# A change to a kernel

A Trainium2 kernel in raw Bass. Each change is traced through the code before it is run; then its result is given, and at the end why.

## The inputs

From the reference program:

~~~python
D_MODEL = 1024
BATCH = 1
SEQ = 128
DEPTH = 2
DEC_BATCH = 1
DEC_SEQ = 512
PAST_LEN = 128
GRID_W = 64
N_MIXERS = 2
N_CONV_LAYERS = (DEPTH + 1) // 2
N_SSD_LAYERS = DEPTH // 2
CONV_K = 31
SSM_INNER = 2 * D_MODEL
SSM_HEAD_DIM = 64
SSM_HEADS = SSM_INNER // SSM_HEAD_DIM
SSM_GROUPS = 4
HEADS_PER_GROUP = SSM_HEADS // SSM_GROUPS
D_STATE = 128
SSM_CONV_K = 5
SSM_CONV_DIM = SSM_INNER + 2 * SSM_GROUPS * D_STATE
SSM_IN_DIM = SSM_INNER + SSM_CONV_DIM + 2 * SSM_HEADS
SSD_CHUNK = 128
N_EXPERTS = 16
EXPERT_FF = D_MODEL
EC_CAPACITY_FACTOR = 2
ALPHA = (2 * DEPTH) ** 0.25
BETA = (8 * DEPTH) ** -0.25
LN_EPS = 1e-5
kernel_name = "hybrid_conv_ssd_ecmoe_diffusion_step"
~~~

The reference program's inputs, by name, type and shape:

~~~text
x_prompt: float32 [1, 128, 1024]
x_sample: float32 [1, 512, 1024]
state_ssd: float32 [1, 1, 2, 32, 64, 128]
c: float32 [1, 1024]
c_ctx: float32 [1024]
ada_w: float32 [2, 1024, 6144]
ada_b: float32 [2, 6144]
ln_mix_g: float32 [2, 1024]
ln_mix_b: float32 [2, 1024]
ln_ffn_g: float32 [2, 1024]
ln_ffn_b: float32 [2, 1024]
conv_pw1_w: float32 [1, 1024, 2048]
conv_pw1_b: float32 [1, 2048]
conv_dw_w: float32 [1, 31, 1024]
conv_dw_b: float32 [1, 1024]
conv_ln_g: float32 [1, 1024]
conv_ln_b: float32 [1, 1024]
conv_pw2_w: float32 [1, 1024, 1024]
conv_pw2_b: float32 [1, 1024]
ssd_in_w: float32 [1, 1024, 5184]
ssd_conv_w: float32 [1, 5, 3072]
ssd_conv_b: float32 [1, 3072]
ssd_dt_bias: float32 [1, 2, 32]
ssd_a_log: float32 [1, 2, 32]
ssd_d_skip: float32 [1, 32]
ssd_norm_w: float32 [1, 2048]
ssd_out_w: float32 [1, 2048, 1024]
router_w: float32 [2, 1024, 16]
moe_w_gate: float32 [2, 16, 1024, 1024]
moe_w_up: float32 [2, 16, 1024, 1024]
moe_w_down: float32 [2, 16, 1024, 1024]
~~~

## The kernel

This version passes the check below. Parts that the changes do not touch are left out, as marked.

~~~python
from contextlib import ExitStack
import numpy as np
import concourse.bass as bass
from concourse import mybir
F32 = mybir.dt.float32
F32R = mybir.dt.float32r
ALU = mybir.AluOpType
ACT = mybir.ActivationFunctionType
AX = mybir.AxisListType
P = 128
D = 1024
KC = D // P
NS = 4
NT = 5
TOK = NT * P
# ... lines 16 to 24 left out
EXPERTS = 16
# ... lines 26 to 29 left out
GC = 512
HEADS = 32
HG = 8
HD = 64
STAPS = 5
R = 3
UNIT = KC * 512
HALF = UNIT // 2
# ... lines 38 to 49 left out
U_SSD = U_MOE0 + 6 * EXPERTS
U_MOE1 = U_SSD + 4 * GROUPS
# ... lines 52 to 54 left out
for _name, _k in (("ada_b", 96), ("pw1_b", 16), ("dw_w", KC * TAPS), ("dw_b", KC), ("cln_g", KC), ("cln_b", KC),
                  ("sc_w", 24 * STAPS), ("sc_b", 24), ("norm_w", 16), ("cond", KC * 2)):
# ... lines 57 to 61 left out
def scan_tasks():
    back = [(1, c, 1, int(c > 0)) for c in range(NS - 1, -1, -1)] + [(1, NS, 0, 1)]
    fwd = [(0, c, 1, int(c < NS - 1)) for c in range(NS)] + [(0, NS, 0, 1)]
    out, last, noff, nst = [], [0, 0], 0, 0
    for task in (x for both in zip(back, fwd) for x in both):
        dr, _, off, stt = task
        out.append(task + (noff, nst, last[dr]))
# ... lines 69 to 79 left out
    def sync(self, but=0):
        self.eng.wait_ge(self.sem, self.off + self.n - but)
def build(nc, w_stream, x_in, params, consts, router, w_dt, ln_rows, pw2_b, ssd_rows, state_in, y_out, state_out):
    ctx = ExitStack()
    with ctx:
        def sb(name, shape):
            return ctx.enter_context(nc.sbuf_tensor(name, shape, F32))
# ... lines 87 to 93 stand in the diff
        par = sb("par", [P, NCOLS])
        mT = sb("mT", [P, DEPTH, 48, 2])
        csil = sb("csil", [P, KC, 2])
        gate_bc = sb("gate_bc", [P, 2, D])
        ln_gb = sb("ln_gb", [P, 2, D])
        wr = sb("wr", [P, DEPTH, KC, EXPERTS])
        st = sb("st", [P, NT, 2, 6])
        mv = sb("mv", [P, NT, 2])
        rst = sb("rst", [P, NT])
        nmean = sb("nmean", [P, 2, NT])
        tmp = sb("tmp", [P, 2, 512])
        SCR = 23472
        scr_at = (nc.sbuf_base + 31) // 32 * 32
        scr = sb("scr", [P, SCR])
        at = {"conv": 0, "moe": 0, "ssd": 0}
        def take(stage, *shape):
            n = int(np.prod(shape))
            o = at[stage]
            at[stage] = o + n
            assert at[stage] <= SCR, (stage, at[stage])
            v = scr[:, o:o + n]
            if len(shape) == 2:
                return v.rearrange("p (a b) -> p a b", b=shape[1])
            if len(shape) == 3:
                return v.rearrange("p (a b c) -> p a b c", b=shape[1], c=shape[2])
            return v
        def take_r(name, stage, *shape):
            o = (at[stage] + 7) // 8 * 8
            at[stage] = o + int(np.prod(shape))
            assert at[stage] <= SCR, (stage, at[stage])
            return nc.alloc_sbuf_tensor_at(name, [P, *shape], F32R, offset=scr_at + 4 * o)
        upad = take("conv", KC, ROWS, PITCH)
        v = take("conv", KC, TOK)
        sig = take("conv", KC, TOK)
        pconv = take("conv", 2, TOK)
        sq = take("conv", 2, TOK)
        rstd = take("conv", TOK)
        pwb = take("conv", D)
# ... lines 132 to 135 left out
        psel = take("moe", NS, 2, CAP_S)
# ... lines 137 to 140 left out
        mark = at["moe"]
        affT = take("moe", TOK)
        work = take("moe", TOK)
        pos = take("moe", TOK)
# ... lines 145 to 147 left out
        at["moe"] = mark
        out_s = [take_r(f"out_s_{n}", "moe", D) for n in "hl"]
        out_p = [take_r(f"out_p_{n}", "moe", D) for n in "hl"]
        PT = take_r("PT", "moe", SAMPLE)
        PT_p = take_r("PT_p", "moe", P)
        xin_h = take_r("xin_h", "moe", 2, KC, SLOTS)
        xin_l = take_r("xin_l", "moe", 2, KC, SLOTS)
        hidT_h = take_r("hidT_h", "moe", KC, SLOTS)
        hidT_l = take_r("hidT_l", "moe", KC, SLOTS)
        w_h = [take_r(f"w_h{i}", "moe", 4, 512) for i in range(NB)]
# ... lines 158 to 163 stand in the diff
        BT = take("ssd", TOK)
        CT = take("ssd", TOK)
        dt = take("ssd", NT, 64)
        da = take("ssd", NT, 64)
        Ex = take("ssd", NT, 192)
        wst = take("ssd", NT, 64)
        srow = take("ssd", 160)
# ... lines 171 to 181 stand in the diff
        at["ssd"] = mark
        aM = take("ssd", 4, 512)
        Em = take("ssd", 4, 512)
# ... lines 185 to 197 stand in the diff
        m_le, m_ge = cst[:, C_LE:C_LE + P], cst[:, C_GE:C_GE + P]
        m_gt, m_lt = cst[:, C_GT:C_GT + P], cst[:, C_LT:C_LT + P]
        ones, mean_w = cst[:, C_ONE:C_ONE + P], cst[:, C_MEAN:C_MEAN + P]
        iota = cst[:, C_IOTA:C_IOTA + CAP_S]
        def par_v(name, *shape):
# ... lines 203 to 206 left out
        pw1_b = par_v("pw1_b")
        dw_w = par_v("dw_w", TAPS)
        dw_b = par_v("dw_b")
        cln_g, cln_b = par_v("cln_g"), par_v("cln_b")
        sc_w, sc_b = par_v("sc_w", STAPS), par_v("sc_b")
# ... lines 212 to 218 stand in the diff
            logits_mm lg_ready exp_ready aff_ready aff_tr posm_ready pos_tr psel_ready acol_ready out_split gather_mm xin_ready
            high_ready low_dve low_pool xsplit gated gu_mm silu_ready hid_ready hidT_tr hidT_ready down_mm down_out pt_tr pt_ready comb_mm comb_added
            dtr_mm dt_a dt_b dt_c da_ready cum_mm ex_ready cproj_mm raw_ready cconv_ready xf_ready xtr_mm xs_a xs_v
            z_mm z_silu y_z rms_a rms_b y_normed ytr_mm yT_ready out_mm out_added cb_mm cbm_ready y_init
            aM_ready seg_mm exp_m m_ready xd_ready yd_mm yd_added xw_ready off_mm off_added st_mm prev_ready
# ... lines 224 to 237 left out
        def glu(c, eng, step, gated, n_gated):
            i = (c // 4) * 8 + 4 + c % 4
            step.eng.wait_ge(s["glu_a"], i + 1)
            step(eng.tensor_tensor(upad[:, c, 0:8, HALO:HALO + GRID_W], upad[:, c, 0:8, HALO:HALO + GRID_W],
                                   sig[:, c, 0:SAMPLE].rearrange("p (r w) -> p r w", w=GRID_W), ALU.mult))
            step(eng.tensor_tensor(upad[:, c, 8, HALO:PITCH], upad[:, c, 8, HALO:PITCH],
                                   sig[:, c, SAMPLE:SAMPLE + PITCH - HALO], ALU.mult))
            step.sync()
            eng.tensor_tensor(upad[:, c, 9, 0:PITCH - HALO], upad[:, c, 9, 0:PITCH - HALO],
                              sig[:, c, SAMPLE + GRID_W - HALO:TOK], ALU.mult).then_inc(gated, 1)
# ... lines 248 to 251 left out
        def _(sp):
            sp.dma_start(par[:, :], params).then_inc(s["par_loaded"], 16)
            for j in range(R):
                sp.dma_start(ring[j][:, :], w_stream[j]).then_inc(landed[j], 16)
                if j == 0:
                    sp.dma_start(cst[:, :], consts).then_inc(s["cst_loaded"], 16)
            sp.dma_start(X[:, :, :], x_in).then_inc(s["x_loaded"], 16)
            def used(u):
# ... lines 260 to 267 left out
                if U_SSD <= u < U_MOE1:
                    g, k = (u - U_SSD) // 4, (u - U_SSD) % 4
                    return ((s["cproj_mm"], 6 * g + 2), (s["cproj_mm"], 6 * g + 6), (s["z_mm"], NT * (g + 1)),
                            (s["out_mm"], 2 * NT * (g + 1)))[k]
# ... lines 272 to 279 left out
            def load(u, p=0):
# ... lines 281 to 283 left out
                sp.dma_start(ring[j][:, 0:w], w_stream[p * 12 + u, :, 0:w]).then_inc(landed[j], 16)
# ... lines 285 to 300 left out
        def _(pe):
            def unit_wait(u0, k, p=0):
                j = (u0 + k) % R
                pe.wait_ge(landed[j], 16 * ((u0 + k) // R + 1) + p * (16 * 12 // R))
                return ring[j][:, :].rearrange("p (k n) -> p k n", n=512)
            def ada(L, u0):
# ... lines 307 to 312 left out
                for u in range(12):
# ... lines 314 to 320 left out
                    if u:
                        if L == 0 and u == 1:
                            pe.wait_ge(s["cst_loaded"], 16)
# ... lines 324 to 328 left out
            def build_hT(b, behind=None):
                if b == 0:
                    pe.wait_ge(s["x_loaded"], 16)
# ... lines 332 to 378 left out
            for i, k in enumerate(CONV_ORDER[:5] + list(CONV_POOL) + CONV_ORDER[5:]):
                if k in CONV_ORDER:
                    pe.wait_ge(s["conv_ready"], CONV_ORDER.index(k) + 1)
                else:
                    pe.wait_ge(s["conv_pool"], CONV_POOL.index(k) + 1)
# ... lines 384 to 392 left out
            pe.wait_ge(s["pwb_loaded"], 16)
# ... lines 394 to 502 left out
            def moe(L, u0):
                b = 2 * L + 1
                pe.wait_ge(s["wr_loaded"], 16)
# ... lines 506 to 512 left out
                pe.wait_ge(s["lgT_ready"], L + 1)
# ... lines 514 to 516 left out
                ins.then_inc(s["logits_tr"], 1)
# ... lines 518 to 540 left out
            pe.wait_ge(s["ssdp_loaded"], 32)
# ... lines 542 to 573 left out
            for g in range(GROUPS):
# ... lines 575 to 578 left out
                pe.wait_ge(landed[j0], 16 * (u0 // R + 1))
# ... lines 580 to 628 left out
                def ydiag(i):
# ... lines 630 to 632 left out
                    pe.wait_ge(s["m_ready"], 2 * n + 2)
# ... lines 634 to 649 left out
                for i, (dr, c, off, stt, noff, nst, prev) in enumerate(scan_tasks()):
                    noff += 8 * g
                    nst += 8 * g
                    if off:
# ... lines 654 to 657 left out
                        pe.wait_ge(s["state_loaded"], 32 * (g + 1))
                        if prev:
                            pe.wait_ge(s["prev_ready"], 8 * g + prev)
                        pe.matmul(bank[4 + noff % 2][:, :], CT[:, c * P:(c + 1) * P], prevS[:, dr, :],
                                  start=True, stop=True).then_inc(s["off_mm"], 1)
                    if stt:
                        pe.wait_ge(s["xw_ready"], nst + 1)
                        if nst % 8 < 2:
                            pe.wait_ge(s["z_silu"], NT * g + 2 + nst % 8)
                        else:
                            pe.wait_ge(s["prev_ready"], nst - 1)
                        pe.matmul(bank[6 + nst % 2][:, :], Btok[:, c, :], xw[:, nst % 2, :], start=True, stop=True)\
                          .then_inc(s["st_mm"], 1)
                    if i < KC:
                        if i == 0:
                            pe.wait_ge(s["exp_m"], 20 * (g + 1))
                        z_part(g, 3, i, w_z)
                for k in range(KC):
# ... lines 676 to 704 stand in the diff
        def _(act):
            step = Steps(act, s["act_step"])
            A = nc.scalar.activation
            def ada(L):
                def bias_cols(u):
# ... lines 710 to 712 left out
                    for i in range(4):
                        c = 4 * u + i
                        A(mT[:, L, c, :], bank[6 + u % 2][:, 2 * i:2 * i + 2], ACT.Identity,
                          bias=ada_bT[:, 48 * L + c:48 * L + c + 1]).then_inc(s["mT_ready"], 1)
                for u in range(12):
# ... lines 718 to 720 left out
                    A(mrow[0:2, u % 2, :], bank[4 + u % 2][0:2, :], ACT.Copy).then_inc(s["mrow_ready"], 1)
# ... lines 722 to 724 left out
            def hT_evac(b):
                L, sh = b // 2, shift_part(b)
                act.wait_ge(s["mT_ready"], 48 * (L + 1))
                for k in range(KC):
                    act.wait_ge(s["hT_tr"], 8 * b + k + 1)
                    A(hT[:, k, 0:SAMPLE], bank[k % 2][:, :], ACT.Identity, bias=mT[:, L, sh + k, 0:1],
                      scale=mT[:, L, sh + 8 + k, 0:1]).then_inc(s["hTs_ready"], 1)
            def gate_evac(b, b0=4):
                for i in range(4):
                    act.wait_ge(s["gate_mm"], 4 * b + i + 1)
                    A(gate_bc[:, i // 2, (i % 2) * 512:(i % 2 + 1) * 512], bank[b0 + i][:, :], ACT.Copy)\
                        .then_inc(s["gate_ready"], 1)
            def normalise(b):
                for t in range(NT):
                    act.wait_ge(s["ln_stat"], NT * b + t + 1)
                    r = rst[:, t:t + 1]
                    step(A(r, r, ACT.Sqrt))
                    step.sync()
                    step(A(nmean[:, 1, t:t + 1], nmean[:, 0, t:t + 1], ACT.Copy, scale=r))
                    step.sync()
                    A(X[:, t, :], X[:, t, :], ACT.Identity, bias=nmean[:, 1, t:t + 1], scale=r)\
                        .then_inc(s["ln_normed"], 1)
            act.wait_ge(s["par_loaded"], 16)
            A(csil[:, :, :].rearrange("p a b -> p (a b)"), cond, ACT.Silu).then_inc(s["cond_ready"], 1)
# ... lines 749 to 752 left out
            for i in range(16):
# ... lines 754 to 756 left out
                if (i // 4) % 2 == 0:
                    bias = pw1_b[:, c:c + 1]
                    step(A(upad[:, c, 0:8, HALO:HALO + GRID_W], a[:, :].rearrange("p (r w) -> p r w", w=GRID_W),
                           ACT.Identity, bias=bias))
                    step(A(upad[:, c, 8, HALO:PITCH], b[:, 0:PITCH - HALO], ACT.Identity, bias=bias))
                    step.sync()
                    A(upad[:, c, 9, 0:PITCH - HALO], b[:, GRID_W - HALO:P], ACT.Identity, bias=bias).then_inc(s["glu_a"], 1)
                else:
# ... lines 765 to 767 left out
                    A(sig[:, c, SAMPLE:TOK], b[:, 0:P], ACT.Sigmoid, bias=bias).then_inc(s["glu_a"], 1)
            ada(1)
            for k in range(KC):
# ... lines 771 to 773 left out
                A(sq[:, k % 2, :], v[:, k, :], ACT.Square).then_inc(s["sq_ready"], 1)
            act.wait_ge(s["var_ready"], 2)
            A(rstd, rstd, ACT.Sqrt).then_inc(s["rstd_ready"], 1)
# ... lines 777 to 795 left out
            def high(L, u0, p, e, m):
# ... lines 797 to 799 left out
                act.wait_ge(landed[j], 16 * ((u0 + u) // R + 1) + p * (16 * 12 // R))
# ... lines 801 to 808 left out
                A(w_h[m % NB][:, :, :], src, ACT.Copy).then_inc(s["high_ready"], 1)
            def silu(L, p, e, h):
# ... lines 811 to 814 left out
                A(hid[0:SLOTS, h, :], bank[2 * h][0:SLOTS, :], ACT.Silu).then_inc(s["silu_ready"], 1)
            def down_evac(L, p, e, h):
# ... lines 817 to 820 left out
                A(bk[0:SLOTS, :], bk[0:SLOTS, :], ACT.Copy, scale=gcol[0:SLOTS, e:e + 1]).then_inc(s["gated"], 1)
                act.wait_ge(s["gated"], 2 * Ei + (h + 1))
                A(out_s[0][64 * e:64 * e + CAP_S, c], bk[0:CAP_S, :], ACT.Copy).then_inc(s["down_out"], 1)
                A(out_p[0][32 * e:32 * e + CAP_P, c], bk[CAP_S:SLOTS, :], ACT.Copy).then_inc(s["down_out"], 1)
            def pair(L, u0, p, last):
                Pi = 8 * L + p
                for e in range(2):
# ... lines 828 to 840 left out
                    if e == 0:
# ... lines 842 to 845 left out
                        A(gcol[0:SLOTS, :], bank[1][0:SLOTS, P:P + 2], ACT.Copy).then_inc(s["pt_ready"], 1)
                        A(PT[:, :], bank[0][:, :], ACT.Copy).then_inc(s["pt_ready"], 1)
                        A(PT_p[0:64, :], bank[1][0:64, 0:P], ACT.Copy).then_inc(s["pt_ready"], 1)
# ... lines 849 to 857 left out
            def moe(L, u0):
# ... lines 859 to 861 left out
                A(lg, lg, ACT.Exp).then_inc(s["exp_ready"], 1)
# ... lines 863 to 874 left out
            act.wait_ge(s["ssdp_loaded"], 32)
            A(srow[:, 64:128], srow[:, 64:128], ACT.Exp).then_inc(s["dt_b"], 1)
            act.wait_ge(s["dt_a"], 2)
            A(dtmp[:, 1, :], dtmp[:, 1, :], ACT.Exp).then_inc(s["dt_b"], 1)
            act.wait_ge(s["dt_a"], 3)
            A(dtmp[:, 2, :], dtmp[:, 2, :], ACT.Ln).then_inc(s["dt_b"], 1)
            def ssd_raw(g, j):
# ... lines 882 to 885 left out
                step(A(raw[:, i % 2, 2:2 + SAMPLE], bank[i % 2][:, :], ACT.Copy))
                step.sync()
                A(raw[:, i % 2, SAMPLE + 6:SAMPLE + 6 + P], bank[2 + i % 2][:, 0:P], ACT.Copy).then_inc(s["raw_ready"], 1)
            def ssd_silu(g, j):
# ... lines 890 to 894 left out
                A(dst, cv[:, i % 2, :], ACT.Silu).then_inc(s["xf_ready"], 1)
            def ssd_xs(g, j):
# ... lines 897 to 899 left out
                dst = Btok[:, 0:NS, :] if j == 0 else xs[:, 0:NS, (j - 2) * P:(j - 1) * P]
                A(dst, src, ACT.Copy).then_inc(s["xs_a"], 1)
            def z_silu(g, t):
                act.wait_ge(s["z_mm"], NT * g + t + 1)
                A(zt[t], bank[(0, 6, 7, 0, 1)[t]][:, :], ACT.Silu).then_inc(s["z_silu"], 1)
            def rms_sqrt(g, ts, n):
                act.wait_ge(s["rms_a"], 2 * g + n)
                A(rms[:, 1, ts], rms[:, 1, ts], ACT.Sqrt).then_inc(s["rms_b"], 1)
# ... lines 908 to 914 stand in the diff
                ssd_raw(g, 0)
                for j in range(6):
                    if j < 5:
                        ssd_raw(g, j + 1)
                    ssd_silu(g, j)
# ... lines 920 to 926 left out
                if g == 0:
                    for c in range(NT):
                        act.wait_ge(s["cum_mm"], NT)
                        o = 192 * (c % 2)
                        A(Ex[:, c, :], bank[(7, 7, 6, 6, 5)[c]][:, o:o + 192], ACT.Exp).then_inc(s["ex_ready"], 1)
                for i in range(2 * NT):
                    n = 10 * g + i
                    if n >= 2:
                        act.wait_ge(s["yd_mm"], n - 1)
                    for dr in range(2):
                        act.wait_ge(s["seg_mm"], 2 * n + dr + 1)
# ... lines 938 to 949 stand in the diff
        def _(pool):
            def moe_low(L, u0):
                with pool.Fori(0, EXPERTS) as E:
                    for m in POOL_LOW:
                        j = (u0 + m // 2) % R
                        pool.wait_ge(s["high_ready"], HALVES * (16 * L + E) + (m + 1))
                        src = ring[j][:, (m % 2) * HALF:(m % 2 + 1) * HALF].rearrange("p (k n) -> p k n", n=512)
                        nc.gpsimd.tensor_tensor(w_l[m % NB][:, :, :], src, w_h[m % NB][:, :, :].bitcast(F32),
                                                ALU.subtract).then_inc(s["low_pool"], 1)
            pool.dma_start(wr[:, :, :, :], router).then_inc(s["wr_loaded"], 16)
            pool.dma_start(pwb[0:1, :], pw2_b).then_inc(s["pwb_loaded"], 16)
            pool.dma_start(ln_gb[:, :, :], ln_rows[0:1].partition_broadcast(P)).then_inc(s["ln_loaded"], 16)
            nc.gpsimd.memset(upad.rearrange("p a b c -> p (a b c)"), 0.0).then_inc(s["upad_zero"], 1)
            pool_step = Steps(pool, s["pool_step"])
            for c in CONV_POOL:
                glu(c, nc.gpsimd, pool_step, s["glu_sig_pool"], CONV_POOL.index(c) + 1)
                out, rows = taps(c)
                pool_step(nc.gpsimd.tensor_scalar(out, rows(0), dw_w[:, c, 0:1], dw_b[:, c:c + 1], ALU.mult, ALU.add))
                for k in range(1, TAPS):
                    prod = pconv[:, k % 2, :].rearrange("p (r w) -> p r w", w=GRID_W)
                    pool_step(nc.gpsimd.tensor_scalar(prod, rows(k), dw_w[:, c, k:k + 1], None, ALU.mult))
                    pool_step.sync()
                    ins = nc.gpsimd.tensor_tensor(out, out, prod, ALU.add)
                    if k < TAPS - 1:
                        pool_step(ins)
                    else:
                        ins.then_inc(s["conv_pool"], 1)
            def ln_shift(b):
                pool.wait_ge(s["ln_loaded"], 16 * (b + 1))
# ... lines 979 to 982 left out
            for b in range(1, 4):
                pool.wait_ge(s["x_ready"], 5 * b)
                pool.wait_ge(s["ln_loaded"], 16 * b)
                pool.dma_start(ln_gb[:, :, :], ln_rows[b:b + 1].partition_broadcast(P)).then_inc(s["ln_loaded"], 16)
                if b != 2:
                    moe_low(b // 2, U_MOE0 if b == 1 else U_MOE1)
                    ln_shift(b)
                    continue
                pool.dma_start(srow, ssd_rows.partition_broadcast(P)).then_inc(s["ssdp_loaded"], 16)
                pool.dma_start(wdt, w_dt).then_inc(s["ssdp_loaded"], 16)
                for g in range(GROUPS):
                    if g:
                        pool.wait_ge(s["y_z"], NT * g)
                    nc.gpsimd.memset(raw, 0.0).then_inc(s["upad_zero"], 1)
                    for dr in range(2):
                        if g:
                            pool.wait_ge(s["off_mm"], 8 * g)
                            pool.wait_ge(s["st_out"], 32 * g)
                        pool.dma_start(prevS[:, dr, :], state_in[dr, :, g * GC:(g + 1) * GC]).then_inc(s["state_loaded"], 16)
                    pool.wait_ge(s["xs_a"], 5 * g + 5)
                    pool.wait_ge(s["xs_v"], 5 * g + 5)
                    def y_init():
                        skip = srow[:, 128 + HG * g:128 + HG * (g + 1)]
                        for t in range(NT):
                            nc.gpsimd.tensor_tensor(
                                Y[:, t, :].rearrange("p (h d) -> p h d", d=HD),
                                xs[:, t, :].rearrange("p (h d) -> p h d", d=HD),
                                skip.rearrange("p (h d) -> p h d", d=1).broadcast_to([P, HG, HD]),
                                ALU.mult).then_inc(s["y_init"], 1)
                    if g == 0:
                        pool.wait_ge(s["da_ready"], 1)
                    for i in range(2 * NT):
# ... lines 1015 to 1020 left out
                        for dr in range(2):
                            h0 = 32 * dr + HG * g + 4 * q
                            nc.gpsimd.tensor_tensor(
# ... lines 1024 to 1026 left out
                                ALU.mult).then_inc(s["aM_ready"], 1)
                    for k, (dr, c) in enumerate([x[:2] for x in scan_tasks() if x[3]]):
                        n = 8 * g + k
                        if n >= 2:
                            pool.wait_ge(s["st_mm"], n - 1)
                        if n == 0:
                            pool.wait_ge(s["dt_c"], 1)
                        h0 = 32 * dr + HG * g
                        nc.gpsimd.tensor_tensor(
# ... lines 1036 to 1041 stand in the diff
                ln_shift(2)
        @block.vector
        def _(dve):
            V = nc.vector
            step = Steps(dve, s["dve_step"])
            def link(ins):
                step(ins)
                step.sync()
            def hT_evac(b):
                L, sh = b // 2, shift_part(b)
                dve.wait_ge(s["mT_ready"], 48 * (L + 1))
                for k in range(KC):
                    dve.wait_ge(s["hT_tr"], 8 * b + k + 1)
                    V.tensor_scalar(hT[:, k, SAMPLE:TOK], bank[2 + k % 2][:, 0:P], mT[:, L, sh + 8 + k, 1:2],
                                    mT[:, L, sh + k, 1:2], ALU.mult, ALU.add).then_inc(s["hTp_ready"], 1)
            def residual(f, t, h, buf, out_sem=None):
                c = slice(h * 512, (h + 1) * 512)
                link(V.tensor_tensor(tmp[:, buf, :], f, gate_bc[:, int(t == NS), c], ALU.mult))
                ins = V.scalar_tensor_tensor(X[:, t, c], X[:, t, c], ALPHA, tmp[:, buf, :], ALU.mult, ALU.add)
# ... lines 1061 to 1064 left out
            def ln_stats(b, t):
# ... lines 1066 to 1070 left out
                step(V.tensor_scalar(nmean[:, 0, t:t + 1], mv[:, t, 0:1], -1.0, None, ALU.mult))
                link(V.tensor_scalar(rst[:, t:t + 1], mv[:, t, 1:2], EPS, None, ALU.add))
                V.reciprocal(rst[:, t:t + 1], rst[:, t:t + 1]).then_inc(s["ln_stat"], 1)
            def ln_scale(b, t):
                dve.wait_ge(s["ln_normed"], NT * b + t + 1)
                dve.wait_ge(s["ln_loaded"], 16 * (b + 1))
                V.tensor_tensor(X[:, t, :], X[:, t, :], ln_gb[:, 0, :], ALU.mult).then_inc(s["ln_scaled"], 1)
# ... lines 1078 to 1085 left out
            dve.wait_ge(s["par_loaded"], 16)
# ... lines 1087 to 1091 left out
            for chunks in CONV_DVE:
                for c in chunks:
                    glu(c, V, step, s["glu_sig"], CONV_ORDER.index(c) + 1)
                for k in range(TAPS):
                    for j, c in enumerate(chunks):
                        out, rows = taps(c)
                        if k == 0:
                            step(V.tensor_scalar(out, rows(0), dw_w[:, c, 0:1], dw_b[:, c:c + 1], ALU.mult, ALU.add))
                            continue
                        step.sync(len(chunks) - 1 - (j if k == TAPS - 1 else 0))
                        ins = V.scalar_tensor_tensor(out, rows(k), dw_w[:, c, k:k + 1], out, ALU.mult, ALU.add)
# ... lines 1103 to 1107 left out
            dve.wait_ge(s["conv_pool"], len(CONV_POOL))
            dve.wait_ge(s["mean_mm"], 1)
            for k in range(KC):
                step(V.tensor_tensor(v[:, k, 0:SAMPLE], v[:, k, 0:SAMPLE], bank[0][:, :], ALU.subtract))
                step.sync()
                V.tensor_tensor(v[:, k, SAMPLE:TOK], v[:, k, SAMPLE:TOK], bank[2][:, 0:P], ALU.subtract).then_inc(s["centered"], 1)
# ... lines 1114 to 1117 left out
            V.reciprocal(rstd[:, SAMPLE:TOK], rstd[:, SAMPLE:TOK]).then_inc(s["var_ready"], 1)
            dve.wait_ge(s["rstd_ready"], 1)
            dve.wait_ge(s["centered"], 8)
            for k in range(KC):
                V.tensor_tensor(v[:, k, :], v[:, k, :], rstd, ALU.mult).then_inc(s["normed"], 1)
# ... lines 1123 to 1175 left out
            def out_low(L, p, e, h):
# ... lines 1177 to 1181 left out
                V.tensor_tensor(out_s[1][64 * a:64 * a + CAP_S, c], bk[0:CAP_S, :],
                                out_s[0][64 * a:64 * a + CAP_S, c].bitcast(F32), ALU.subtract).then_inc(s["out_split"], 1)
                V.tensor_tensor(out_p[1][32 * a:32 * a + CAP_P, c], bk[CAP_S:SLOTS, :],
                                out_p[0][32 * a:32 * a + CAP_P, c].bitcast(F32), ALU.subtract).then_inc(s["out_split"], 1)
# ... lines 1186 to 1236 left out
            def moe(L, u0):
# ... lines 1238 to 1246 left out
                V.tensor_copy(work[0:EXPERTS, SAMPLE:TOK], bank[5][0:EXPERTS, 0:P]).then_inc(s["lgT_ready"], 1)
                dve.wait_ge(s["logits_tr"], L + 1)
# ... lines 1249 to 1252 left out
                V.tensor_tensor(lg, lgp, bc(small[:, 0, :]), ALU.subtract).then_inc(s["lg_ready"], 1)
# ... lines 1254 to 1256 left out
                V.tensor_tensor(aff, lg, bc(small[:, 2, :]), ALU.mult).then_inc(s["aff_ready"], 1)
# ... lines 1258 to 1270 left out
                V.tensor_tensor(pos[0:E, :], pos[0:E, :], work[0:E, :], ALU.mult).then_inc(s["posm_ready"], 1)
# ... lines 1272 to 1299 left out
            dve.wait_ge(s["ssdp_loaded"], 32)
# ... lines 1301 to 1324 left out
            V.scalar_tensor_tensor(da, dt, -1.0, arow, ALU.mult, ALU.mult).then_inc(s["da_ready"], 1)
# ... lines 1326 to 1349 left out
            for g in range(GROUPS):
                if g:
                    dve.wait_ge(s["out_mm"], 10 * g)
# ... lines 1353 to 1360 left out
                if g == 0:
                    dve.wait_ge(s["ex_ready"], 5)
                    V.tensor_tensor(wst, dt, Ex[:, :, 64:128], ALU.mult).then_inc(s["dt_c"], 1)
                dve.wait_ge(s["cb_mm"], g + 1)
                for dr in range(2):
# ... lines 1366 to 1370 left out
                    V.tensor_tensor(CBm[:, dr, SAMPLE:TOK], bank[5][:, 0:P], m, ALU.mult).then_inc(s["cbm_ready"], 1)
                dve.wait_ge(s["cbm_ready"], 4 * (g + 1))
                for i in range(2 * NT + 1):
                    if i < 2 * NT:
                        n = 10 * g + i
                        c, q = i // 2, i % 2
                        for dr in range(2):
# ... lines 1378 to 1381 left out
                            V.tensor_tensor(Xd[:, a, :].rearrange("p (h d) -> p h d", d=HD),
                                            xs[:, c, 256 * q:256 * (q + 1)].rearrange("p (h d) -> p h d", d=HD),
                                            dt[:, c, h0:h0 + 4].rearrange("p (h d) -> p h d", d=1).broadcast_to([P, 4, HD]),
                                            ALU.mult).then_inc(s["xd_ready"], 1)
                            dve.wait_ge(s["exp_m"], 2 * n + dr + 1)
                            V.tensor_tensor(Em[:, a, :].rearrange("p (h k) -> p h k", k=P),
                                            Em[:, a, :].rearrange("p (h k) -> p h k", k=P),
                                            CBm[:, dr, c * P:(c + 1) * P].rearrange("p (h k) -> p h k", h=1)
                                            .broadcast_to([P, 4, P]), ALU.mult).then_inc(s["m_ready"], 1)
                    if i:
# ... lines 1392 to 1395 left out
                        y = Y[:, c, 256 * q:256 * (q + 1)]
                        V.tensor_tensor(y, y, bank[4 + n % 2][:, 0:256], ALU.add).then_inc(s["yd_added"], 1)
                dve.wait_ge(s["yd_added"], 10 * (g + 1))
                dve.wait_ge(s["state_loaded"], 32 * (g + 1))
                for dr, c, off, stt, noff, nst, prev in scan_tasks():
# ... lines 1401 to 1405 left out
                    if prev:
                        dve.wait_ge(s["prev_ready"], 8 * g + prev)
                    if off:
# ... lines 1409 to 1412 left out
                        link(V.tensor_tensor(tm.rearrange("p (h d) -> p h d", d=HD),
                                             bank[4 + noff % 2][:, :].rearrange("p (h d) -> p h d", d=HD),
                                             bc(Ex[:, c, h0:h0 + HG]), ALU.mult))
                        V.tensor_tensor(Y[:, c, :], Y[:, c, :], tm, ALU.add).then_inc(s["off_added"], 1)
                    if stt:
                        pv = prevS[:, dr, :]
                        own = bank[6 + nst % 2][:, :]
                        dve.wait_ge(s["st_mm"], nst + 1)
                        if off:
                            link(V.tensor_tensor(pv.rearrange("p (h d) -> p h d", d=HD), pv.rearrange("p (h d) -> p h d", d=HD),
                                                 bc(Ex[:, c, 128 + h0:128 + h0 + HG]), ALU.mult))
                            V.tensor_tensor(pv, pv, own, ALU.add).then_inc(s["prev_ready"], 1)
                        else:
                            V.tensor_copy(pv, own).then_inc(s["prev_ready"], 1)
                dve.wait_ge(s["off_added"], 8 * (g + 1))
                def norm_y(t0, t1, n):
                    for t in range(t0, t1):
                        dve.wait_ge(s["z_silu"], NT * g + t + 1)
                        V.tensor_tensor(Y[:, t, :], Y[:, t, :], zt[t], ALU.mult).then_inc(s["y_z"], 1)
                    for t in range(t0, t1):
                        dve.wait_ge(s["y_z"], NT * g + t + 1)
                        link(V.tensor_tensor_reduce(out=tmp[:, t % 2, :], in0=Y[:, t, :], in1=Y[:, t, :], scale=1.0,
                                                    scalar=0.0, op0=ALU.mult, op1=ALU.add, accum_out=rms[:, 0, t:t + 1]))
                    link(V.tensor_scalar(rms[:, 1, t0:t1], rms[:, 0, t0:t1], 1.0 / GC, EPS, ALU.mult, ALU.add))
                    V.reciprocal(rms[:, 1, t0:t1], rms[:, 1, t0:t1]).then_inc(s["rms_a"], 1)
                    dve.wait_ge(s["rms_b"], 2 * g + n)
                    for t in range(t0, t1):
                        V.tensor_scalar(Y[:, t, :], Y[:, t, :], rms[:, 1, t:t + 1], None, ALU.mult)\
# ... lines 1441 to 1446 stand in the diff
                    dve.wait_ge(s["out_mm"], 10 * g + i + 1)
                    if g and i == 0:
                        dve.wait_ge(s["out_added"], 10 * g)
                    f = facc_s[:, t, h * 512:(h + 1) * 512]
                    V.tensor_tensor(f, f, bank[i % 8][:, :], ALU.add).then_inc(s["out_added"], 1)
# ... lines 1452 to 1456 left out
def kernel(**inputs):
# ... lines 1458 to 1466 left out
    units = np.empty((UNITS, P, UNIT), np.float32)
# ... lines 1468 to 1471 left out
    for L, u0 in ((0, U_MOE0), (1, U_MOE1)):
        v = units[u0:u0 + 6 * EXPERTS].reshape(EXPERTS, 6, P, UNIT)
# ... lines 1474 to 1478 left out
    for g in range(GROUPS):
        u = U_SSD + 4 * g
# ... lines 1481 to 1483 left out
        units[u, :, 0:UNIT // 2] = bc
        units[u, :, UNIT // 2:] = 0
        units[u + 1] = blocks(w_in[:, 2048 + g * GC:2048 + (g + 1) * GC])[0]
        units[u + 2] = blocks(w_in[:, g * GC:(g + 1) * GC])[0]
        units[u + 3] = w_out[g * GC:(g + 1) * GC].reshape(4, P, D).transpose(1, 0, 2).reshape(P, -1)
    x = np.concatenate([a["x_sample"].reshape(NS, P, D), a["x_prompt"].reshape(1, P, D)]).transpose(1, 0, 2)
    cols = {
# ... lines 1491 to 1494 left out
        "norm_w": feat(a["ssd_norm_w"][0]),
# ... lines 1496 to 1499 left out
    consts = np.concatenate([i == j, i <= j, i >= j, i > j, i < j, np.ones((P, P)), np.full((P, P), 1.0 / D),
# ... lines 1501 to 1512 left out
    for name, arr in feeds.items():
        arr = np.ascontiguousarray(arr)
        arrays[name] = arr
        args.append(nc.dram_tensor(name, arr.shape, mybir.dt.from_np(arr.dtype), kind="ExternalInput").ap())
    args.append(nc.dram_tensor("y_out", (P, NT, D), F32, kind="ExternalOutput").ap())
    args.append(nc.dram_tensor("state_out", (2, P, HEADS * HD), F32, kind="ExternalOutput").ap())
# ... lines 1519 to 1524 left out
~~~

## The check

Each version is built for the chip and then run in the instruction-level simulator with its race detector on. The run must end, and the outputs must be finite and agree with the reference within bounds. A version can fail by a data race, a semaphore race, a deadlock, NaN or inf, wrong values, a read of memory that it has not written, or a refusal by the build. The simulator fills memory that was never written with NaN and refuses most reads of bytes that still belong to an earlier tile. The race detector takes semaphore waits and drains, with what follows from them, as order. Queue order serves between TensorE's matmuls and transposes, except in the row-tile case below; on another engine it does not order a compute instruction's write after an earlier compute instruction's read, whatever the distance. It also counts as data races, when nothing orders them, two engines on one PSUM bank and 32-partition quadrant, reads included; two matmuls from different row tiles of one tiling mode into one bank and quadrant; and two Pool instructions in which different Q7 cores both read or both write the same 16 partitions, the cores being counted from each operand's start partition. A wait on an engine's compute instruction covers its earlier compute instructions. Most reads of SBUF or PSUM bytes last written under another tensor's name are refused, padding included.

## Change 1, to the kernel above

~~~diff
--- before.py
+++ after.py
@@ -87,7 +87,11 @@
         def sem(name):
             return ctx.enter_context(nc.semaphore(name))
         bank = [ctx.enter_context(nc.psum_tensor(f"bank{i}", [P, 512], F32)) for i in range(8)]
-        ring = [sb(f"ring{i}", [P, UNIT]) for i in range(R)]
+        ring, ring_low = [], []
+        for i in range(R):
+            slot_at = (nc.sbuf_base + 31) // 32 * 32
+            ring.append(sb(f"ring{i}", [P, UNIT]))
+            ring_low.append(nc.alloc_sbuf_tensor_at(f"ring_low{i}", [P, UNIT], F32R, offset=slot_at))
         X = sb("X", [P, NT, D])
         hT = sb("hT", [P, KC, TOK])
         cst = sb("cst", [P, NCONST])
@@ -158,6 +162,7 @@
         w_l = [take_r(f"w_l{i}", "moe", 4, 512) for i in range(NB)]
         facc_m = hT[:, :, :].rearrange("p a b -> p (a b)").rearrange("p (a b) -> p a b", b=D)
         facc_s = take("ssd", NT, D)
+        XS_AT = at["ssd"]
         xs = take("ssd", NT, GC)
         Y = take("ssd", NT, GC)
         Btok = take("ssd", NT, P)
@@ -171,11 +176,12 @@
         prevS = take("ssd", 2, GC)
         rms = take("ssd", 2, NT)
         mark = at["ssd"]
+        CB_AT = (mark + 7) // 8 * 8
         CBm = take("ssd", 2, NT * P)
         at["ssd"] = mark
         dtmp = take("ssd", 3, NT * 64)
         at["ssd"] = mark + 2 * NT * P
-        mark = at["ssd"]
+        mark = at["ssd"] = (at["ssd"] + 7) // 8 * 8
         raw = take("ssd", 2, SAMPLE + P + 8)
         cv = take("ssd", 2, TOK)
         xf = take("ssd", 2, TOK)
@@ -185,13 +191,21 @@
         end = at["ssd"]
         at["ssd"] = mark
         zt14 = take("ssd", 4, GC)
-        yT = take("ssd", 4, TOK)
+        yT_h = take_r("yT_h", "ssd", 4, TOK)
+        yT_l4 = take_r("yT_l4", "ssd", 4, P)
+        at["ssd"] = mark
+        yT_l = take_r("yT_l", "ssd", NS, 4, P)
         at["ssd"] = end
         Xd = take("ssd", 4, 256)
         at["ssd"] = end
         wdt = take("ssd", KC, 64)
         at["ssd"] = end + 4 * 256
+        after_xw = at["ssd"]
         xw = take("ssd", 2, GC)
+        wo_h = []
+        for at["ssd"] in (CB_AT, XS_AT, XS_AT + D, after_xw):
+            wo_h.append(take_r(f"wo_h{len(wo_h)}", "ssd", D))
+        at["ssd"] = after_xw + 2 * GC
         zt0 = take("ssd", GC)
         zt = [zt0] + [zt14[:, i, :] for i in range(4)]
         ident = cst[:, C_ID:C_ID + P]
@@ -212,7 +226,7 @@
         norm_w = par_v("norm_w")
         cond = par_v("cond")
         landed = [sem(f"slot_landed{i}") for i in range(R)]
-        names = """lgT_ready logits_tr pool_step glu_sig_pool conv_pool x_loaded par_loaded cst_loaded wr_loaded ln_loaded pwb_loaded ssdp_loaded state_loaded
+        names = """wo_high wo_low yT_low lgT_ready logits_tr pool_step glu_sig_pool conv_pool x_loaded par_loaded cst_loaded wr_loaded ln_loaded pwb_loaded ssdp_loaded state_loaded
             dve_step act_step adab_ready cond_ready ada_mm mrow_ready ada_tr mT_ready
             hT_tr hTs_ready hTp_ready gate_mm gate_ready upad_zero pw1_done glu_a glu_sig conv_ready mean_mm centered
             sq_ready var_mm var_ready rstd_ready normed v_ready f_mm f_added ln_stat ln_normed ln_scaled x_ready
@@ -676,29 +690,39 @@
                     z_part(g, 4, k, w_z)
                 j3 = (u0 + 3) % R
                 pe.wait_ge(landed[j3], 16 * ((u0 + 3) // R + 1))
-                w_o = ring[j3][:, :].rearrange("p (k n) -> p k n", n=D)
+                wo_l = ring_low[j3][:, :].rearrange("p (k n) -> p k n", n=D)
                 def turn_y(t):
                     n = NT * g + t
                     pe.wait_ge(s["y_normed"], n + 1)
                     if t >= 2:
                         pe.wait_ge(s["yT_ready"], 4 * (n - 1))
+                        pe.wait_ge(s["yT_low"], 4 * (n - 1))
                     for i in range(4):
                         ins = pe.transpose(bank[4 + t % 2][:, i * P:(i + 1) * P], Y[:, t, i * P:(i + 1) * P], ident)
                     ins.then_inc(s["ytr_mm"], 1)
                 for t in range(NS):
                     turn_y(t)
+                pe.wait_ge(s["wo_high"], 4 * (g + 1))
                 pe.wait_ge(s["z_silu"], NT * (g + 1))
                 pe.wait_ge(s["prev_ready"], 8 * (g + 1))
                 for i in range(2 * NT):
                     t, h = i // 2, i % 2
                     if i == 4:
                         turn_y(NS)
-                    pe.wait_ge(s["yT_ready"], 4 * (NT * g + (NT if i >= 4 else t + 1)))
+                    pe.wait_ge(s["yT_low"], 4 * (NT * g + (NT if i >= 4 else t + 1)))
                     if i >= 8:
                         pe.wait_ge(s["out_added"], 10 * g + i - 7)
+                    n = slice(h * 512, (h + 1) * 512)
                     for k in range(4):
-                        ins = pe.matmul(bank[i % 8][:, :], yT[:, k, t * P:(t + 1) * P], w_o[:, k, h * 512:(h + 1) * 512],
-                                        start=(k == 0), stop=(k == 3))
+                        yh = yT_h[:, k, t * P:(t + 1) * P]
+                        yl = yT_l[:, t, k, :] if t < NS else yT_l4[:, k, :]
+                        pe.matmul(bank[i % 8][:, :], yh, wo_h[k][:, n], start=(k == 0), stop=False)
+                        pe.matmul(bank[i % 8][:, :], yl, wo_h[k][:, n], start=False, stop=False)
+                    for k in range(4):
+                        if i == 0:
+                            pe.wait_ge(s["wo_low"], 4 * g + k + 1)
+                        ins = pe.matmul(bank[i % 8][:, :], yT_h[:, k, t * P:(t + 1) * P], wo_l[:, k, n],
+                                        start=False, stop=(k == 3))
                     ins.then_inc(s["out_mm"], 1)
             moe(1, U_MOE1)
         @block.scalar
@@ -908,7 +932,7 @@
             def yT_evac(g, t):
                 act.wait_ge(s["ytr_mm"], NT * g + t + 1)
                 for i in range(4):
-                    A(yT[:, i, t * P:(t + 1) * P], bank[4 + t % 2][:, i * P:(i + 1) * P], ACT.Copy,
+                    A(yT_h[:, i, t * P:(t + 1) * P], bank[4 + t % 2][:, i * P:(i + 1) * P], ACT.Copy,
                       scale=norm_w[:, 4 * g + i:4 * g + i + 1]).then_inc(s["yT_ready"], 1)
             for g in range(GROUPS):
                 act.wait_ge(s["upad_zero"], g + 2)
@@ -938,12 +962,20 @@
                         A(Em[:, 2 * (n % 2) + dr, :], bank[2 * dr + n % 2][:, :], ACT.Exp).then_inc(s["exp_m"], 1)
                 for t in range(1, NS):
                     z_silu(g, t)
+                j3 = (U_SSD + 4 * g + 3) % R
+                act.wait_ge(landed[j3], 16 * ((U_SSD + 4 * g + 3) // R + 1))
+                act.wait_ge(s["m_ready"], 20 * (g + 1))
+                for k in range(4):
+                    if k == 1:
+                        act.wait_ge(s["xw_ready"], 8 * (g + 1))
+                    if k == 3:
+                        act.wait_ge(s["st_mm"], 8 * (g + 1))
+                    A(wo_h[k][:, :], ring[j3][:, k * D:(k + 1) * D], ACT.Copy).then_inc(s["wo_high"], 1)
                 rms_sqrt(g, slice(0, NS), 1)
                 z_silu(g, NS)
-                for t in range(NS):
+                rms_sqrt(g, slice(NS, NT), 2)
+                for t in range(NT):
                     yT_evac(g, t)
-                rms_sqrt(g, slice(NS, NT), 2)
-                yT_evac(g, NS)
             normalise(2)
             moe(1, U_MOE1)
         @block.gpsimd
@@ -1036,6 +1068,12 @@
                             xw[:, n % 2, :].rearrange("p (h d) -> p h d", d=HD), xs[:, c, :].rearrange("p (h d) -> p h d", d=HD),
                             wst[:, c, h0:h0 + HG].rearrange("p (h d) -> p h d", d=1).broadcast_to([P, HG, HD]),
                             ALU.mult).then_inc(s["xw_ready"], 1)
+                    j3 = (U_SSD + 4 * g + 3) % R
+                    for k in range(4):
+                        pool.wait_ge(s["wo_high"], 4 * g + k + 1)
+                        w = slice(k * D, (k + 1) * D)
+                        nc.gpsimd.tensor_tensor(ring_low[j3][:, w], ring[j3][:, w], wo_h[k][:, :].bitcast(F32),
+                                                ALU.subtract).then_inc(s["wo_low"], 1)
                     for dr, n in ((1, 7), (0, 8)):
                         pool.wait_ge(s["prev_ready"], 8 * g + n)
                         pool.dma_start(state_out[dr, :, g * GC:(g + 1) * GC], prevS[:, dr, :]).then_inc(s["st_out"], 16)
@@ -1441,6 +1479,14 @@
                          .then_inc(s["y_normed"], 1)
                 norm_y(0, NS, 1)
                 norm_y(NS, NT, 2)
+                for t in range(NT):
+                    dve.wait_ge(s["yT_ready"], 4 * (NT * g + t + 1))
+                    for i in range(4):
+                        c = 4 * g + i
+                        V.scalar_tensor_tensor(yT_l[:, t, i, :] if t < NS else yT_l4[:, i, :],
+                                               bank[4 + t % 2][:, i * P:(i + 1) * P], norm_w[:, c:c + 1],
+                                               yT_h[:, i, t * P:(t + 1) * P].bitcast(F32), ALU.mult, ALU.subtract)\
+                         .then_inc(s["yT_low"], 1)
                 step.sync()
                 for i in range(2 * NT):
                     t, h = i // 2, i % 2
~~~

### Trace

**1. Hunks in order.**
- `ring_low{i}` F32R views are placed at the same offsets as `ring{i}`.
- `XS_AT` records where `xs` starts.
- `CB_AT` is recorded, and the SSD mark is rounded up to 8 words.
- `yT` becomes `yT_h` and `yT_l4`, with `yT_l` placed again at `mark`. `wo_h[0..3]` go over `CBm`, `xs`, `xs`+1024 words and `after_xw`.
- Semaphores `wo_high`, `wo_low`, `yT_low` are added.
- PE: `turn_y` also waits `yT_low`, and the output product becomes three terms.
- ACT: evacuates into `yT_h`, makes `wo_h`, and runs both `rms_sqrt` calls before the evacuations.
- Pool: writes `ring_low`.
- DVE: writes `yT_l` and `yT_l4` from banks 4 and 5.

**2. Addresses in `scr`, in words.** `facc_s` takes 0..5120, so `XS_AT` = 5120. `xs` ends at 7680, `Y` at 10240, `Btok` at 10880, `BT` and `CT` at 12160, `dt` and `da` at 12800, `Ex` at 13760, `wst` at 14080, `srow` at 14240, `prevS` at 15264 and `rms` at 15274. `CB_AT` = 15280. `CBm` is 15274..16554. The new mark is 16560.

From the mark:
- `raw` = 2·648 = 1296 words, 16560..17856
- `cv` 17856..19136, `xf` 19136..20416
- `aM` 16560..18608, `Em` 18608..20656, so `end` = 20656
- `zt14` 16560..18608
- `yT_h` 18608..21168, `yT_l4` 21168..21680
- `yT_l` (4·4·128 = 2048) 16560..18608
- `Xd` 20656..21680
- `after_xw` 21680, which is where `xw` starts; `xw` and `wo_h3` both fill 21680..22704
- `zt0` ends at 23216, within 23472

Space closes. `yT_l` lies exactly on `zt14` and `aM`, and covers all of `raw`.

**3. `ring_low`: does Pool overwrite bytes that ACT still reads?** Pool waits `wo_high` for 4g+k+1, which comes from the ACT copy that read columns k·D..(k+1)·D. Each subtraction reads and writes the same positions at the same width. PE waits `wo_low` 4g+k+1 at i = 0, and later i follow on the PE queue. The reload of unit 3 waits `out_mm` 2·NT·(g+1), behind those reads. The names agree too: PE reads `ring_low` after Pool has written it under that name.

**4. `wo_h` over live data.**
- k = 0 needs `CBm` free. ACT waits `m_ready` 20(g+1), raised by the multiplications that read `CBm`.
- k = 1, 2 need `xs` free. The `Xd` reads precede those `m_ready` increments on DVE. The Pool reads are covered by `xw_ready` 8(g+1), with `y_init` earlier on the same engine.
- k = 3 needs `xw` free, and `st_mm` 8(g+1) covers the PE reads.

In the next group `ssd_xs` follows that group's transposes on PE, which stand behind the output matmuls. Pool's `xw` writes stand behind `xs_a` 5g+5. These overlays close.

**5. Can the new order on ACT and DVE lock?** For g = 0, ACT finishes `z_silu` 1..3 before its waits on `m_ready`, `xw_ready` and `st_mm`, so PE's wait on `z_silu` 2 and 3 is met. `rms_sqrt(...,1)` needs `rms_a` 1. DVE's second `norm_y` needs `z_silu` 5, issued before `rms_sqrt(...,2)`. PE's `turn_y(2)` needs `yT_ready` 4 and `yT_low` 4, and DVE reaches the latter after both norms without any output matmul. `turn_y(4)` needs 12 of each, from t = 2. No cycle is seen.

**6. Banks 4 and 5.** DVE at t waits `yT_ready` 4(NT·g+t+1), so ACT has left that bank. ACT at t+1 uses the other one. PE reuses the bank for t+2 only after `yT_low` 4(n−1). The output product for i = 4 and 5 waits for `yT_low` 4(NT·g+5). No collision. `scalar_tensor_tensor` takes one PSUM tensor, a `[P,1]` scalar and an SBUF tensor, and the Trainium skill's PSUM page allows one PSUM tensor input to VectorE.

**7. `yT_l` over `zt14` within one group.** DVE reads `zt[t]` in the product that raises `y_z`, and waits `y_z` NT·g+t+1 for every t before the row sums. The later `yT_l` writes stand behind these waits, so that write after read is ordered.

**8. Who else writes 16560..18608, and behind what?** Pool does, at the head of the next group:

`if g: pool.wait_ge(s["y_z"], NT * g)` then `nc.gpsimd.memset(raw, 0.0)`.

Take the passage from g = 0 to g = 1. The wait is `y_z` ≥ 5, raised by the last multiplication with `zt[4]`. While only `zt14` lay there that wait sufficed. Now DVE, after `y_z` reaches 5, still does the row sum, the reciprocal and the wait on `rms_b` 2. It then raises `y_normed`, waits for `yT_ready`, and only then writes `yT_l[:, 0..3]`. PE reads `yT_l` later still, up to i = 7.

Does an earlier Pool wait cover this? Before the memset Pool waits `wo_high` 4, then `prev_ready` 7 and 8, then issues the state DMAs. All of those hold before the `yT_l` writes: `wo_high` precedes ACT's evacuations, and `prev_ready` is raised in the scan. The waits on `off_mm` and `st_out` come after the memset and concern `prevS`. No printed line makes Pool wait `yT_low` or `out_mm`.

Is the opposite order forced, memset before `yT_l`? The memset raises `upad_zero`, which ACT waits for only in the next group's `act.wait_ge(s["upad_zero"], g + 2)`. Neither DVE nor PE in group 0 waits on it in the printed lines. So Pool's write and DVE's write of 16560..17856 are unordered, and so are Pool's write and PE's reads of `yT_l` for t = 0, 1 and half of 2.

**9. What does the likely timing give?** The memset can start at `y_z` 5, while DVE has several instructions and two cross-engine waits to go. The zeros would then land first and `yT_l` would overwrite them. `raw`'s halo columns would next be read in group 1 with bytes last written under `yT_l`. That would be a refused read, but it lies later than the unordered pair of writes.

**10. Remaining overlays.** `aM` of group 1 is written behind `xs_a` and `xs_v` of that group, past PE's output matmuls. `cv` is written behind `out_mm` 10·g on DVE. `yT_h` and `yT_l4` fall on `Em` and `Xd`, whose PE readers finished before `yd_added`, on which `Y` and the transposes depend. Only `raw`'s memset is left bare.

**11. Weighing.** Race on `raw` against `yT_l`, at the step from group 0 to group 1, on every schedule since no semaphore path joins the two. The stale-name read of the halo comes behind it. Forecast: the race detector reports Pool's memset of `raw` against DVE's writes, or PE's reads, of `yT_l`.

Verdict before the run: it fails with a data race (chance of passing: 4 in 100).

### Result

The version failed with a data race.

~~~text
RaceCondition: Single-core race (core 0)
WRITE(yT_l_70) without proper synchronization with prior op WRITE(scr) which is Pool instruction #162, but this WRITE is only synchronized with Pool instructions through #155.
Prior Instruction I-9548 :  PL Memset wait:S[y_z]>=5 out=[dt.float32@scr_set+16560:[[23472, 128], [1, 1296]]] mode=Const constant=0  update:S[upad_zero]++1
Current Instruction I-11567 : DVE TensorScalarPtr wait:S[yT_ready]>=4 out=[dt.float32r@yT_l_70_set:[[2048, 128], [1, 128]]] in=[dt.float32@bank4_set:[[512, 128], [1, 128]], dt.float32@par_set+528:[[560, 128], [1, 1]], dt.float32@yT_h_68_set:[[2560, 128], [1, 128]]] op0=AluOpType.mult reverse0=False op1=AluOpType.subtract reverse1=False apply_transpose=False is_tensor_scalar_addr=False is_scalar_tensor_tensor=True is_tensor_tensor_scan=False negate_second_output=False  update:S[yT_low]++1
~~~

## Trying a fix

Step 8 found this fault: the memset of `raw` at 16560..17856 waits only `y_z` 5, and `yT_l_70` is written later behind `yT_ready` 4. `out_mm` 10·g supplies the missing order after both DVE's writes and PE's last reads; `yT_low` would leave the reads bare.

~~~diff
--- before.py
+++ after.py
@@ -1025,5 +1025,5 @@
                 for g in range(GROUPS):
                     if g:
-                        pool.wait_ge(s["y_z"], NT * g)
+                        pool.wait_ge(s["out_mm"], 10 * g)
                     nc.gpsimd.memset(raw, 0.0).then_inc(s["upad_zero"], 1)
                     for dr in range(2):
~~~

Each group raises `out_mm` ten times, and PE waits `yT_low` before its products, so the memset now follows all uses of `yT_l` and, through DVE's queue, of `zt14`. Pool has already issued every `wo_low` increment of that group, and PE needs no next-group `upad_zero`, so no cycle appears. The halo becomes `scr` again before ACT fills `raw`. The main remaining risk is a second fault at a left-out line, such as a stale name or an ordering of `cv`. Chance of passing: 88 in 100.

The patched version passed the check.

The run confirms that the memset of `raw` behind `out_mm` 10·g passes the check; the patched version was not run on a chip. It cures the fault and keeps the whole change. It gives up the memset's overlap with the previous group's second norm, evacuations and output products. `raw` ends halfway through t = 2 of `yT_l`, last read at i = 5, so a wait for `10 * g - 4` should also serve, though no run tried it.

## Why change 1 failed

A clear of reused scratch needs a wait that follows the last writer and reader there. Before the change `zt14` held the last data of the group in those words, and `y_z` follows its reads; the old `yT` began after `zt14`.

The architecture page of the Trainium skill says that engines run in parallel and synchronize only through semaphores. On a chip, a memset between the `yT_l` writes and PE's reads zeroes words that PE needs. An early one leaves `yT_l` values in the padding of `raw`, which the printed ACT copies do not rewrite. Neither outcome was run.

The trace in hindsight. Step 8 decided it, with the layout in step 2; both hold.

Step 9's timing is a guess about which write lands first. Its refused read of the halo was not reached in the failing version, and the patched version does not have it, since its memset follows the `yT_l` uses. Steps 4 and 10 rest partly on left-out lines for the next group's transposes and `aM`. The failing run does not settle the later overlays; the patched version passed with them in place.

To carry over. When a new buffer is laid over scratch that another engine clears at the head of the next loop trip, check that the waits the clear stands behind cover the new buffer's last writer and reader, not just those of the data that lay there before.
